# Final feed-forward group: one more four-chunk block on the token-row path with its own turn timing, plus the low-half products of the last output chunks

A Trainium2 kernel in Tile, reviewed for correctness before it was run.

## The reference

~~~python
import jax, jax.numpy as jnp
from jax import lax
import numpy as np
D_MODEL = 2048
BATCH = 1
SEQ = 256
DEPTH = 1
N_META = 16
BLOCK = 128
PAD = BLOCK - N_META
EPS = 1e-6
MASK_VALUE = -1e30
FOX_HEADS = 8
FOX_HEAD_DIM = D_MODEL // 16
FOX_WIDTH = FOX_HEADS * FOX_HEAD_DIM
GLA_HEADS = 4
GLA_KEY_WIDTH = D_MODEL // 2
GLA_VAL_WIDTH = D_MODEL
GLA_DK = GLA_KEY_WIDTH // GLA_HEADS
GLA_DV = GLA_VAL_WIDTH // GLA_HEADS
GLA_RANK = 16
GLA_TAU = 16.0
GLA_CHUNK = 64
D_FF = 4 * D_MODEL
SPLITS = (FOX_WIDTH, FOX_WIDTH, FOX_WIDTH, FOX_HEADS,
          GLA_KEY_WIDTH, GLA_KEY_WIDTH, GLA_VAL_WIDTH, GLA_VAL_WIDTH, GLA_RANK,
          D_MODEL, D_MODEL)
D_IN_PROJ = 3 * FOX_WIDTH + FOX_HEADS + 2 * GLA_KEY_WIDTH + 2 * GLA_VAL_WIDTH + GLA_RANK + 2 * D_MODEL
kernel_name = "fox_gla_gated_hybrid_block"
def rmsnorm(x, g):
    xf = x.astype(jnp.float32)
    y = xf * lax.rsqrt(jnp.mean(xf * xf, axis=-1, keepdims=True) + EPS)
    return (y * g.astype(jnp.float32)).astype(x.dtype)
def split_heads(t, h):
    b, l, _ = t.shape
    return t.reshape(b, l, h, -1).transpose(0, 2, 1, 3)
def forgetting_attention(q, k, v, f_logit, b_forget):
    B, L, _ = q.shape
    Lp = L + PAD
    pad4 = ((0, 0), (0, 0), (PAD, 0), (0, 0))
    qh = jnp.pad(split_heads(q, FOX_HEADS), pad4)
    kh = jnp.pad(split_heads(k, FOX_HEADS), pad4)
    vh = jnp.pad(split_heads(v, FOX_HEADS), pad4)
    log_f = jax.nn.log_sigmoid((f_logit + b_forget).astype(jnp.float32))
    log_f = jnp.pad(log_f.transpose(0, 2, 1), ((0, 0), (0, 0), (PAD, 0)))
    c = jnp.cumsum(log_f, axis=-1)
    scale = FOX_HEAD_DIM ** -0.5
    pos = np.arange(Lp)
    outs = []
    for i in range(Lp // BLOCK):
        q0, q1 = i * BLOCK, (i + 1) * BLOCK
        s = jnp.einsum('bhqd,bhkd->bhqk', qh[:, :, q0:q1], kh[:, :, :q1],
                       preferred_element_type=jnp.float32) * scale
        s = s + c[:, :, q0:q1, None] - c[:, :, None, :q1]
        mask = (pos[None, :q1] <= pos[q0:q1, None]) & (pos[None, :q1] >= PAD)
        s = jnp.where(mask, s, MASK_VALUE)
        p = jax.nn.softmax(s, axis=-1)
        outs.append(jnp.einsum('bhqk,bhkd->bhqd', p.astype(vh.dtype), vh[:, :, :q1]))
    o = jnp.concatenate(outs, axis=2)[:, :, PAD:]
    return o.transpose(0, 2, 1, 3).reshape(B, L, FOX_WIDTH)
def gated_linear_attention(q, k, v, g):
    B, L, _ = q.shape
    Lp = L + PAD
    N, C = Lp // GLA_CHUNK, GLA_CHUNK
    def chunks(t):
        t = jnp.pad(t.astype(jnp.float32), ((0, 0), (PAD, 0), (0, 0)))
        return t.reshape(B, N, C, GLA_HEADS, -1).transpose(0, 3, 1, 2, 4)
    qc = chunks(q) * (GLA_DK ** -0.5)
    kc, vc, gc = chunks(k), chunks(v), chunks(g)
    b = jnp.cumsum(gc, axis=3)
    b_last = b[:, :, :, -1:]
    q_dec = qc * jnp.exp(b)
    k_inv = kc * jnp.exp(-b)
    k_end = kc * jnp.exp(b_last - b)
    causal = np.tril(np.ones((C, C), dtype=bool))
    a = jnp.where(causal, jnp.einsum('bhnck,bhnsk->bhncs', q_dec, k_inv), 0.0)
    o_intra = jnp.einsum('bhncs,bhnsv->bhncv', a, vc)
    def step(S, inp):
        qd, ke, vv, dl = inp
        o = jnp.einsum('bhck,bhkv->bhcv', qd, S)
        S = S * dl[..., None] + jnp.einsum('bhck,bhcv->bhkv', ke, vv)
        return S, o
    S0 = jnp.zeros((B, GLA_HEADS, GLA_DK, GLA_DV), jnp.float32)
    xs = (jnp.moveaxis(q_dec, 2, 0), jnp.moveaxis(k_end, 2, 0), jnp.moveaxis(vc, 2, 0),
          jnp.moveaxis(jnp.exp(b_last[:, :, :, 0]), 2, 0))
    _, o_inter = lax.scan(step, S0, xs)
    o = o_intra + jnp.moveaxis(o_inter, 0, 2)
    return o.transpose(0, 2, 3, 1, 4).reshape(B, Lp, GLA_VAL_WIDTH)[:, PAD:]
def head_rmsnorm(o, g):
    B, L, _ = o.shape
    oh = o.reshape(B, L, GLA_HEADS, GLA_DV)
    oh = oh * lax.rsqrt(jnp.mean(oh * oh, axis=-1, keepdims=True) + EPS)
    return oh.reshape(B, L, GLA_VAL_WIDTH) * g.astype(jnp.float32)
def hybrid_mixer(xn, w_in, b_forget, w_alpha2, b_alpha, gla_norm_g, w_o_fox, w_o_gla, w_out):
    proj = xn @ w_in
    split_points = np.cumsum(SPLITS)[:-1].tolist()
    (fq, fk, fv, ff, gq, gk, gv, gr, ga, gate_fox, gate_gla) = jnp.split(proj, split_points, axis=-1)
    o_fox = forgetting_attention(fq, fk, fv, ff, b_forget)
    g_log = jax.nn.log_sigmoid((ga @ w_alpha2 + b_alpha).astype(jnp.float32)) / GLA_TAU
    o_gla = gated_linear_attention(gq, gk, gv, g_log)
    o_gla = (head_rmsnorm(o_gla, gla_norm_g) * jax.nn.silu(gr.astype(jnp.float32))).astype(xn.dtype)
    y = jax.nn.sigmoid(gate_fox) * (o_fox @ w_o_fox) + jax.nn.sigmoid(gate_gla) * (o_gla @ w_o_gla)
    return y @ w_out
def squared_relu_mlp(xn, w1, w2):
    return jnp.square(jax.nn.relu(xn @ w1)) @ w2
def setup_inputs(seed: int = 0) -> dict:
    key = jax.random.key(seed)
    ks = jax.random.split(key, 16)
    nrm = lambda k, shape, fan_in: jax.random.normal(k, shape, jnp.float32) * (fan_in ** -0.5)
    gain = lambda k, shape: 1.0 + 0.02 * jax.random.normal(k, shape, jnp.float32)
    return {
        "x": jax.random.normal(ks[0], (BATCH, SEQ, D_MODEL), jnp.float32),
        "meta_tokens": jax.random.normal(ks[1], (N_META, D_MODEL), jnp.float32),
        "norm_mix_g": gain(ks[2], (DEPTH, D_MODEL)),
        "w_in": nrm(ks[3], (DEPTH, D_MODEL, D_IN_PROJ), D_MODEL),
        "b_forget": jax.random.uniform(ks[4], (DEPTH, FOX_HEADS), jnp.float32, 1.0, 5.0),
        "w_alpha2": nrm(ks[5], (DEPTH, GLA_RANK, GLA_KEY_WIDTH), GLA_RANK),
        "b_alpha": 0.01 * jax.random.normal(ks[6], (DEPTH, GLA_KEY_WIDTH), jnp.float32),
        "gla_norm_g": gain(ks[7], (DEPTH, GLA_VAL_WIDTH)),
        "w_o_fox": nrm(ks[8], (DEPTH, FOX_WIDTH, D_MODEL), FOX_WIDTH),
        "w_o_gla": nrm(ks[9], (DEPTH, GLA_VAL_WIDTH, D_MODEL), GLA_VAL_WIDTH),
        "w_out": nrm(ks[10], (DEPTH, D_MODEL, D_MODEL), D_MODEL),
        "norm_mlp_g": gain(ks[11], (DEPTH, D_MODEL)),
        "w_ff1": nrm(ks[12], (DEPTH, D_MODEL, D_FF), D_MODEL),
        "w_ff2": nrm(ks[13], (DEPTH, D_FF, D_MODEL), D_FF),
        "final_norm_g": gain(ks[14], (D_MODEL,)),
    }
def reference(x, meta_tokens, norm_mix_g, w_in, b_forget, w_alpha2, b_alpha, gla_norm_g,
              w_o_fox, w_o_gla, w_out, norm_mlp_g, w_ff1, w_ff2, final_norm_g):
    B = x.shape[0]
    meta = jnp.broadcast_to(meta_tokens[None].astype(x.dtype), (B, N_META, D_MODEL))
    h = jnp.concatenate([meta, x], axis=1)
    for l in range(DEPTH):
        h = h + hybrid_mixer(rmsnorm(h, norm_mix_g[l]), w_in[l], b_forget[l], w_alpha2[l],
                             b_alpha[l], gla_norm_g[l], w_o_fox[l], w_o_gla[l], w_out[l])
        h = h + squared_relu_mlp(rmsnorm(h, norm_mlp_g[l]), w_ff1[l], w_ff2[l])
    return rmsnorm(h, final_norm_g)[:, N_META:]
_drawn_inputs = setup_inputs
def setup_inputs(seed=0):
    import zlib
    import numpy as np
    out = dict(_drawn_inputs(seed))
    spreads = {}
    factors = {'norm_mix_g': 3.667,
     'b_alpha': 8.0,
     'gla_norm_g': 8.0,
     'norm_mlp_g': 11.643,
     'final_norm_g': 7.759}
    for name, (base, spread) in spreads.items():
        noise = np.random.default_rng([zlib.crc32(name.encode()), seed]).standard_normal(out[name].shape)
        drawn = base * np.exp(spread * noise) if base else spread * noise
        out[name] = __import__('jax').numpy.asarray(drawn.astype(out[name].dtype))
    for name, factor in factors.items():
        out[name] = (out[name] * factor).astype(out[name].dtype)
    return out
~~~

## The kernel before

This version passed the check below.

Parts that the change does not touch are left out, as marked.

~~~python
from contextlib import ExitStack, nullcontext
import concourse.bass as bass
import concourse.tile as tile
from concourse import mybir
from concourse._compat import with_exitstack
F32 = mybir.dt.float32
F32R = mybir.dt.float32r
BF16 = mybir.dt.bfloat16
I32 = mybir.dt.int32
AF = mybir.ActivationFunctionType
ALU = mybir.AluOpType
AX = mybir.AxisListType
PSUM = bass.MemoryType.PSUM
P = 128
D = 2048
KT = D // P
NM = 16
NT = 256
NA = NM + NT
EPS = 1e-6
FOX_H, FOX_D = 8, 128
GLA_H, GLA_DK, GLA_DV = 4, 256, 512
C = 64
K0 = NM + C
D_FF = 8192
NG = 4
MASKED = -1e30
BIG = 3.0e38
RAW = 5
NL = 4
O_FQ, O_FK, O_FV, O_FF = 0, 1024, 2048, 3072
O_GQ, O_GK, O_GV, O_GR = 3080, 4104, 5128, 7176
O_GA, O_GF, O_GG = 9224, 9240, 11288
def stream():
# ... lines 35 to 50 left out
    s += [("out", 128 * j, 0) for j in range(KT)]
    for g in range(NG):
        s += [("ff1", 2048 * g + 128 * j, 0) for j in range(KT)]
        s += [("ff2", 128 * j, 2048 * g) for j in range(KT)]
    return s
@with_exitstack
def trunk(ctx: ExitStack, tc: tile.TileContext, hT, w_small, w_all, consts, w_alpha2, out):
# ... lines 58 to 62 left out
    const = ctx.enter_context(tc.tile_pool(name="const", bufs=1))
    keep = ctx.enter_context(tc.tile_pool(name="keep", bufs=1))
    wp = ctx.enter_context(tc.tile_pool(name="wp", bufs=5))
    tmp = ctx.enter_context(tc.tile_pool(name="tmp", bufs=2))
    dram = ctx.enter_context(tc.tile_pool(name="dram", bufs=1, space=bass.MemoryType.DRAM))
    pg = ctx.enter_context(tc.tile_pool(name="pg", bufs=3, space=PSUM))
    px = ctx.enter_context(tc.tile_pool(name="px", bufs=5, space=PSUM))
    cum = ExitStack()
    lin = cum.enter_context(tc.tile_pool(name="lin", bufs=1))
    def bank(pool, s):
        return pool.tile([P, 512], F32, tag="bank", name=nm(s))
    waiting = []
    def later(n, fn):
        waiting.append([n, fn])
    def issued():
        for e in list(waiting):
# ... lines 79 to 86 left out
    HK = KT // 2
    def pair(meta=False, low=False):
        n = HK * P
        w = wp.tile([P, 2 * n + 64], F32R, tag="w", name=nm("w"))
        a, b = (0, 20) if meta else (56, 56) if low else (24, 24)
        return [w[:, at : at + n].rearrange("p (k m) -> p k m", m=P) for at in (a, n + b)]
    def weight_half(c, i, hi=None, meta=False, low=False):
        raw = wp.tile([P, HK * P], F32, tag="raw", name=nm("raw"), bufs=RAW)
        upper, lo = pair(meta, low)
        if hi is None:
            hi = upper
        def step(k0, n):
# ... lines 99 to 105 left out
        return hi, lo, step
    def next_weights(keep_hi=None, meta=False, low=False):
        c = chunk[0]
        chunk[0] += 1
        parts = []
        for i in range(2):
            hi, lo, step = weight_half(c, i, None if keep_hi is None else keep_hi[:, HK * i : HK * (i + 1), :], meta, low)
            copied = step(0, HK)
            parts.append((hi, lo))
        made(copied)
        return lambda k: (parts[k // HK][0][:, k % HK, :], parts[k // HK][1][:, k % HK, :])
    behind = []
    def made(copied):
        for e in list(behind):
            e[0] -= 1
            if e[0] <= 0:
                behind.remove(e)
                with tc.issue_after(copied):
                    e[1]()
    def wide_weights(c0, q):
        k0 = 4 * q
        parts = []
        for i in range(2):
            raw = wp.tile([P, HK * P], F32, tag="raw", name=nm("raw"), bufs=RAW)
# ... lines 130 to 135 left out
            nc.vector.tensor_tensor(lo, r, hi.bitcast(F32), op=ALU.subtract)
            parts.append([t.rearrange("p k c m -> p k (c m)") for t in (hi, lo)])
        made(copied)
        return lambda k: tuple(t[:, k % 2, :] for t in parts[k % 4 // 2])
    def steps(ap):
        return ap.rearrange("p (i a e) -> p a i e", a=4, e=4)
    def row(x):
        return x.rearrange("p o t -> p (o t)")
    def mac2(ps, hi, lo, x, first, last):
        nc.tensor.matmul(steps(ps), hi, steps(row(x)), start=first, stop=False)
        nc.tensor.matmul(steps(ps[:, 0:NT]), lo, steps(x[:, 0, :]), start=False, stop=last)
    def mac3(ps, hi, lo, k, first, last):
        if hi is not None:
            nc.tensor.matmul(steps(ps[:, X_LO]), hi, steps(x_lo[:, k]), start=first, stop=False, skip_group_check=True)
        if lo is not None:
            nc.tensor.matmul(steps(ps[:, 0:NA]), lo, steps(x_hi[:, k]), start=False, stop=last and hi is None, skip_group_check=True)
        if hi is not None:
            nc.tensor.matmul(steps(ps[:, 0:NA]), hi, steps(x_hi[:, k]), start=False, stop=last, skip_group_check=True)
    def gemm2(w, x, k0=0, nk=KT, pool=None):
        ps = bank(pool or pg, "ps")
        for k in range(nk):
# ... lines 157 to 168 left out
    def join(ps):
        b = tmp.tile([P, NM], F32, tag="join", name=nm("join"))
        nc.scalar.copy(b, ps[:, NA : NA + NM])
        nc.vector.tensor_tensor(ps[:, 0:NM], ps[:, 0:NM], b, op=ALU.add)
    def total(ps, t=None):
        b = tmp.tile([P, NT], F32, tag="evb", name=nm("evb"), bufs=1)
        nc.scalar.copy(b, ps[:, NT:512])
        if t is None:
            t = tmp.tile([P, NT], F32, tag="evt", name=nm("evt"), bufs=4)
# ... lines 178 to 182 left out
    def split(pool, tag, src, bufs=None):
        kw = {} if bufs is None else {"bufs": bufs}
        hi = pool.tile(list(src.shape), F32R, tag=tag + "h", name=nm(tag + "h"), **kw)
        lo = pool.tile(list(src.shape), F32R, tag=tag + "l", name=nm(tag + "l"), **kw)
# ... lines 187 to 192 left out
    ones_r = const.tile([P, NA], F32R, name="ones")
# ... lines 194 to 196 left out
    def halves(n):
        return [scratch[0].tile([P, NA], F32R, tag=t, name=nm(t), bufs=1)[:, 0:n] for t in ("csh", "csl")]
    def root_of_sums(y, ps, part, v, scale):
        hi, lo = halves(y.shape[-1])
        split_to(hi, lo, part)
        nc.tensor.matmul(ps, ones_r[:, 0:P], hi, start=True, stop=False)
        nc.tensor.matmul(ps, ones_r[:, 0:P], lo, start=False, stop=True)
        root(y, ps, v, part, scale)
    def root(y, ps, v, r, scale):
        nc.vector.tensor_scalar(v, ps, scale, EPS, op0=ALU.mult, op1=ALU.add)
        nc.vector.tensor_scalar(r.bitcast(I32), v.bitcast(I32), 1, None, op0=ALU.logical_shift_right)
        nc.vector.tensor_scalar(y.bitcast(I32), r.bitcast(I32), -1.0, 1597463007.0, op0=ALU.mult, op1=ALU.add)
        for _ in range(3):
# ... lines 210 to 212 left out
    def operand(pool, name, nk=KT, at=0, **kw):
        t = pool.tile([P, at + nk * 2 * NT], F32R, name=nm(name), **kw)
        return t[:, at:].rearrange("p (k o t) -> p k o t", o=2, t=NT)
    h = keep.tile([P, KT, NA + 3], F32, name="h")
    ROW = 576
    x_row = keep.tile([P, 0 + KT * ROW + 24], F32R, tag="s1", name="x")[:, 0 : 0 + KT * ROW].rearrange(
# ... lines 219 to 221 left out
    X_LO = slice(NM, NM + NA)
    cons = const.tile([P, 425], F32, name="cons")
    ident, scan = cons[:, 0:P], cons[:, P : P + NA]
    ggn, ba, bf = cons[:, 400:416], cons[:, 416:424], cons[:, 424:425]
    room = keep.tile([P, KT * 2 * NT + 64], F32, tag="s2", name="room")
# ... lines 227 to 240 left out
    NF = 7
# ... lines 242 to 246 left out
    def first_weights(c0, n, k0):
        raw = wp.tile([P, HK * P], F32, tag="raw", name=nm("raw"), bufs=RAW)
# ... lines 249 to 267 left out
    stages = {}
    def load_stage(s, part):
        c0, n = ((0, 4), (4, 3))[part]
        w = first_weights(c0, n, 2 * s)
        stages.setdefault(s, []).append(w)
        return w[2](0, n) if s else w[2]
    load_a, load_b = load_stage(0, 0), load_stage(0, 1)
# ... lines 275 to 278 left out
    for cols in (NT, NT, NT, NT):
        nc.tensor.matmul(warm[:, 0:cols], ones[:, 0:P], ones[:, 0:cols], start=True, stop=True)
    for s in range(1, 3):
        load_h(nc.sync, 2 * s, 2)
        load_stage(s, 0)
        load_stage(s, 1)
    for s in range(KT // 2):
# ... lines 286 to 307 left out
        at = [(w[0][:, c], w[1][:, c]) for w, n in ((wa, 4), (wb, 3)) for c in range(n)]
        def products(c, k, part):
            hi, lo = at[c][0][:, k % 2, :], at[c][1][:, k % 2, :]
            ps, st, sp = first_ps[c], k == 0, k == KT - 1
            if c == NF - 1:
                mac3(ps, hi if part == 0 else None, lo if part else None, k, st, sp and part == 1)
            elif part == 0:
                nc.tensor.matmul(steps(ps), hi, steps(row(x[:, k])), start=st, stop=False)
            else:
                nc.tensor.matmul(steps(ps[:, 0:NT]), lo, steps(x[:, k, 0]), start=False, stop=sp)
        if s < KT // 2 - 1:
            groups = [range(4), range(4, NF)] if s else [range(2), range(2, 4), range(4, NF)]
            order = [(c, 2 * s + kk, part) for g in groups for kk in range(2) for part in range(2) for c in g]
        else:
            order = [(c, 2 * s + kk, part) for c in range(NF) for kk in range(2) for part in range(2)]
        for o in order:
            products(*o)
# ... lines 325 to 337 left out
    for i in range(2):
        w = pair(meta=True)[0]
        nc.gpsimd.memset(w.bitcast(F32), 0.0)
        ws = wsm[:, HK * i : HK * (i + 1), :]
        nc.scalar.copy(w[:, :, 0:40], ws)
        nc.vector.tensor_tensor(w[:, :, 64:104], ws, w[:, :, 0:40].bitcast(F32), op=ALU.subtract)
        small.append(w)
    rb = keep.tile([P, NA], F32, tag="rb", name="rb")
    def norm1():
        root_of_sums(rb, bank(px, "prb")[:, 0:NA], acc[:, 0, :], acc[:, 1, :], 1.0 / D)
    rbt = rb[:, NM:NA]
    ga = lin.tile([P, NA], F32R, name="ga")
# ... lines 350 to 352 left out
    eb_all = lin.tile([P, 8, NT], F32, name="eb_all")
    ends = lin.tile([P, 8, 5], F32, name="ends")
    en_all = lin.tile([P, 8, NA], F32, name="en_all")
    def decays(hd):
# ... lines 357 to 362 left out
        for i in range(2):
            b = ba[:, 2 * hd + i : 2 * hd + i + 1]
            z = pz[i][:, 0:NA]
            nc.tensor.matmul(z, wst[:, P * i : P * (i + 1)], ga, start=True, stop=True)
            nc.scalar.activation(za[:, i, :], z, AF.Abs, bias=b)
            nc.vector.tensor_scalar(zm[:, i, :], z, b, 0.0, op0=ALU.add, op1=ALU.min)
# ... lines 369 to 374 left out
        e, half = ends[:, two, :], tmp.tile([P, 2, 4], F32, tag="half", name=nm("half"))
        nc.vector.tensor_scalar(half, za[:, :, C - 1 : 4 * C : C], 0.5, None, op0=ALU.mult)
        nc.vector.tensor_tensor(e[:, :, 1:4], half[:, :, 0:3], half[:, :, 1:4], op=ALU.add)
        nc.vector.tensor_tensor(e[:, :, 4:5], e[:, :, 2:3], e[:, :, 3:4], op=ALU.add)
# ... lines 379 to 388 left out
    fdram = dram.tile([1, FOX_H * NA], F32, name="fdram")
# ... lines 390 to 401 left out
    def og_tile():
        if not og_box:
            og_box.append(operand(keep, "og", at=56, tag="s2"))
        return og_box[0]
    def gla_gates(ts):
        sg = att.tile([P, 4, NT], F32, tag="sg", name=nm("sg"))
        for i in range(4):
            t = ts[i] if ts else total(gemm2(next_weights(), x))
            nc.vector.tensor_tensor(t, t, rbt, op=ALU.mult)
            nc.scalar.activation(sg[:, i, :], t, AF.Sigmoid)
            nc.vector.tensor_tensor(sg[:, i, :], sg[:, i, :], t, op=ALU.mult)
        return sg
    def padded(pool, name, cols, dtype=F32):
        t = pool.tile([P, cols], dtype, name=name)
# ... lines 416 to 418 left out
    NB = NA - 4 * C
# ... lines 420 to 423 left out
    v0 = [lin.tile([P, GLA_DV], F32R, name=n) for n in ("v0h", "v0l")]
    own = lin.tile([C, 4, NB], F32, name="own")
# ... lines 426 to 430 left out
    def gla_head(hd, sg, ready=None):
        eb, en, end = (t[:, 2 * hd : 2 * hd + 2, :] for t in (eb_all, en_all, ends))
        kx = att.tile([P, 2, 2, 3 * C], F32, tag="kx", name=nm("kx"))
        kz = att.tile([P, 2, 4, NB], F32, tag="kz", name=nm("kz"))
        qx = att.tile([P, 2, 2 * NT - 6 * NB], F32, tag="qx", name=nm("qx"))
# ... lines 436 to 443 left out
        if ready:
            ps = gemm_all(next_weights(meta=True))
            keys(0, ready[1])
            keys(1, ps)
        else:
            for i in range(2):
                keys(i, gemm_all(next_weights(meta=True)))
        for i in range(2):
            t = ready[0][:, i, :] if ready else total(gemm2(next_weights(), x))
            for q, n, at in ((0, Q1, 0), (Q1, Q3, NT)):
                nc.vector.scalar_tensor_tensor(qx[:, i, at : at + n], t[:, q : q + n], GLA_DK ** -0.5,
# ... lines 455 to 485 left out
        v1 = att.tile([P, GLA_DV], F32, tag="v1", name=nm("v1"))
        vz = att.tile([P, P], F32, tag="vz", name=nm("vz"))
        pv = []
        def turn(i, vT):
            if not pv:
                pv.extend(bank(px, s) for s in ("p0", "p1"))
# ... lines 492 to 500 left out
        for i in range(4):
            ps = gemm_all(next_weights(meta=True))
            vT = tmp.tile([P, NA], F32, tag="vT", name=nm("vT"))
            nc.vector.tensor_tensor(vT, ps[:, 0:NA], rb, op=ALU.mult)
            nc.gpsimd.tensor_copy(vg[:, NB * i : NB * (i + 1)], vT[:, 4 * C :])
            later(2 - i % 2 if hd else 1, lambda i=i, vT=vT: turn(i, vT))
        oT = att.tile([P, 4, NT], F32, tag="oT", name=nm("oT"))
        so = att.tile([P, 4, NT], F32, tag="so", name=nm("so"))
        rg = so[:, 2, :]
        st = {}
        def outputs():
            a0 = split(att, "a0", at0)
            cz = so[:, 3, 0 : 4 * NB]
            pos = [bank(px, "po") for _ in range(2)]
            parts = [(slice(P * n, P * (n + 1)), pos[n // 2][:, NT * (n % 2) : NT * (n % 2 + 1)], n % 2) for n in range(4)]
            for v, o, j in parts:
                for n, (e, b) in enumerate(((v0[0], a0[0]), (v0[0], a0[1]), (v0[1], a0[0]))):
                    nc.tensor.matmul(o, e[:, v], b, start=(j == 0 and n == 0), stop=False, skip_group_check=True)
            pz = bank(px, "po")[:, 0 : 4 * NB]
            nc.tensor.matmul(pz, vz, az, start=True, stop=True)
            nc.scalar.copy(cz, pz)
            for v, o, j in parts:
                nc.tensor.matmul(o[:, Q1:], v1[:, v], at1, start=False, stop=True, skip_group_check=True)
            for i, po in enumerate(pos):
                pj = po.rearrange("p (j t) -> p j t", t=NT)
# ... lines 526 to 542 left out
        later(3, sums)
        if sg is None:
            sg = gla_gates(None)
            st["sg"] = sg
            scale()
# ... lines 548 to 550 left out
    att = cum.enter_context(tc.tile_pool(name="att", bufs=1, reuse_waits="tile"))
    join(first_ps[NF - 1])
    ts = [total(ps) for ps in first_ps[0:4]]
    qd0 = att.tile([P, 4, NT], F32, tag="so", name=nm("qd"))[:, 0:2, :]
# ... lines 555 to 557 left out
    for k in range(KT):
        if k == HK:
            norm1()
        w = small[k // HK][:, k % HK, :]
        mac3(ps, w, None, k, k == 0, k == KT - 1)
    join(ps)
    nc.scalar.copy(both[0:40], ps[64:104, 0:NA])
# ... lines 565 to 576 left out
    for hd in range(GLA_H):
        later(1 + 3 * hd, lambda hd=hd: with_table(decays, hd))
    later(3 * GLA_H - 1, lambda: with_table(forget))
    gla_head(0, sg0, (qd0, first_ps[NF - 1]))
    for hd in range(1, GLA_H):
        gla_head(hd, None)
    flush()
    og = og_tile()
    cum.close()
    branches = ExitStack()
    late = branches.enter_context(tc.tile_pool(name="late", bufs=1, reuse_waits="tile"))
    of = operand(late, "of", FOX_H, at=24)
    negc = late.tile([P, FOX_H, NA], F32, name="negc")
    nc.gpsimd.dma_start(negc.rearrange("p h t -> p (h t)"), fdram.to_broadcast([P, FOX_H * NA]))
    fox = ExitStack()
    att = fox.enter_context(tc.tile_pool(name="fox", bufs=2, reuse_waits="tile"))
    BL = ((0, NM + P, 0), (1, NA, NM + P))
    NC = P // NM
# ... lines 595 to 602 left out
    def fox_head(hd):
        fk = att.tile([P, NA], F32, tag="fk", name=nm("fk"))
        fq = att.tile([P, NT], F32, tag="fq", name=nm("fq"))
        ps = gemm_all(next_weights(meta=True))
        nc.vector.tensor_tensor(fk, ps[:, 0:NA], rb, op=ALU.mult)
        t = total(gemm2(next_weights(), x))
        nc.vector.scalar_tensor_tensor(fq, t, FOX_D ** -0.5, rbt, op0=ALU.mult, op1=ALU.mult)
        fks, fqs = split(att, "fks", fk, 1), split(att, "fqs", fq[:, P:], 1)
        pr_ = att.tile([P, 416], F32, tag="pr", name=nm("pr"))
        st = att.tile([P, 8], F32, tag="st", name=nm("st"))
        nc0 = att.tile([P, NM + P], F32, tag="nc0", name=nm("nc0"), bufs=1)
# ... lines 614 to 617 left out
        def scores():
            pq = bank(px, "pq")
            for b, n, at0 in BL:
                s = pq[:, at0 : at0 + n]
                if b == 0:
                    nc.tensor.matmul(s, fq[:, 0:P], fk[:, 0:n], start=True, stop=True)
                else:
                    three(s, fqs, fks, True, True)
                pp = pr_[:, at0 : at0 + n]
                nc.vector.tensor_tensor_reduce(pp, s, nc0 if b == 0 else negc[:, hd, :], -1.0, BIG, op0=ALU.add, op1=ALU.min,
# ... lines 628 to 631 left out
            for b, n, at0 in BL:
                pp = pr_[:, at0 : at0 + n]
                nc.vector.tensor_scalar(pp, pp, st[:, 4 + b : 5 + b], None, op0=ALU.mult)
        later(1, scores)
        ps = gemm_all(next_weights(meta=True))
        vT = tmp.tile([P, NA], F32, tag="vT", name=nm("vT"))
        nc.vector.tensor_tensor(vT, ps[:, 0:NA], rb, op=ALU.mult)
        va, pa = [], []
        vb = att.tile([P, P], F32, tag="vb", name=nm("vb"))
        pT = att.tile([P, P], F32, tag="pT", name=nm("pT"))
        four = hd % 4
        if four == 0:
            corner["v"], corner["p"], corner["o"] = (att.tile([P, 4, 2, NM], F32, tag=t, name=nm(t), bufs=1)
# ... lines 645 to 654 left out
        def turn_p():
            pt = bank(px, "pt")
            q1 = NM + P
            for c, at0 in ((0, P), (1, q1 + 2 * P)):
                nc.gpsimd.tensor_copy(pgr[:, four, c, :], pr_[:, at0 : at0 + NM])
            nc.tensor.transpose(pt[:, 0:P], pr_[:, q1 + P : q1 + 2 * P], ident)
            nc.tensor.transpose(pt[:, P : 2 * P], pr_[:, 0:P], ident)
            nc.tensor.transpose(pt[:, 2 * P : 3 * P], pr_[:, q1 : q1 + P], ident)
            nc.scalar.copy(pT, pt[:, 0:P])
            pa.extend(split(att, "pa", pt[:, P : 3 * P], 1))
        def out_v():
            po = bank(px, "pof")
            three(po[:, 0:NT], va, pa, True, False)
            nc.tensor.matmul(po[:, P:NT], vb, pT, start=False, stop=True)
            nc.scalar.copy(of[:, hd, 0, :], po[:, 0:NT])
            nc.vector.tensor_tensor(of[:, hd, 1, :], po[:, 0:NT], of[:, hd, 0, :].bitcast(F32),
                                    op=ALU.subtract)
            nc.scalar.copy(og4[:, four], corners(po[:, 0:NT]))
        def out_corners():
# ... lines 674 to 678 left out
            nc.vector.tensor_tensor(pz.rearrange("p (b q) -> p b q", q=NM), same,
                                    pu[:, 2 * P - NM : 2 * P].unsqueeze(1).to_broadcast([P, NC, NM]), op=ALU.mult)
            later(1, lambda: fill_corners(pu, vz, pz))
        def fill_corners(pu, vz, pz):
            nc.tensor.matmul(pu[:, 2 * P : 3 * P], vz, pz, start=True, stop=True)
            nc.vector.tensor_tensor(og4, og4, pu[:, 2 * P : 3 * P].rearrange("p (h c q) -> p h c q", c=2, q=NM),
                                    op=ALU.add)
# ... lines 686 to 693 left out
    for hd in range(FOX_H):
        fox_head(hd)
    def gate():
        t = total(gemm2(next_weights(), x))
        nc.gpsimd.tensor_tensor(t, t, rbt, op=ALU.mult)
        s = late.tile([P, NT], F32, tag="gate", name=nm("gate"), bufs=6)
        nc.scalar.activation(s, t, AF.Sigmoid)
        return s
    ahead = [gate() for _ in range(4)]
    flush()
    fox.close()
    mix = ExitStack()
    yf = mix.enter_context(tc.tile_pool(name="mix", bufs=1, reuse_waits="tile")).tile([P, KT, NT], F32, name="yf")
    for j0 in range(0, KT, 2):
        gates = ahead if j0 == 0 else [gate() for _ in range(4)]
        w = next_weights()
        for j in range(2):
            t = total(gemm2(w, of, k0=8 * j, nk=8))
            nc.vector.tensor_tensor(gates[2 * j], gates[2 * j], t, op=ALU.mult)
        for j in range(2):
            t = total(gemm2(next_weights(), og))
            nc.vector.tensor_tensor(t, gates[2 * j + 1], t, op=ALU.mult)
            nc.vector.tensor_tensor(yf[:, j0 + j, :], gates[2 * j], t, op=ALU.add)
    y = operand(keep, "y", at=16, tag="s1")
    for j in range(KT):
        split_to(y[:, j, 0, :], y[:, j, 1, :], yf[:, j, :])
    mix.close()
    branches.close()
    gat = ctx.enter_context(tc.tile_pool(name="gat", bufs=2, reuse_waits="tile"))
    scratch[0] = gat
    ht = h[:, :, NM:NA]
    x2 = operand(keep, "x2", at=24, tag="s2")
    def square_sum(j, acc):
        if j == 0:
            nc.scalar.activation(acc, ht[:, j, :], AF.Square)
        else:
            sq = gat.tile([P, NT], F32, tag="hsq", name=nm("hsq"))
            nc.scalar.activation(sq, ht[:, j, :], AF.Square)
            nc.gpsimd.tensor_tensor(acc, acc, sq, op=ALU.add)
    def add_residual(j, ps):
        b = tmp.tile([P, NT], F32, tag="evb", name=nm("evb"), bufs=1)
        nc.scalar.copy(b, ps[:, NT:512])
        nc.vector.tensor_tensor(ht[:, j, :], ps[:, 0:NT], ht[:, j, :], op=ALU.add)
        nc.vector.tensor_tensor(ht[:, j, :], ht[:, j, :], b, op=ALU.add)
    acc2 = gat.tile([P, NT], F32, tag="acc", name="acc2", bufs=1)
    for j in range(KT):
        add_residual(j, gemm2(next_weights(), y))
        nc.scalar.activation(x2[:, j, 0, :], ht[:, j, :], AF.Identity, scale=gain(1, j))
        nc.vector.scalar_tensor_tensor(x2[:, j, 1, :], ht[:, j, :], gain(1, j),
                                       x2[:, j, 0, :].bitcast(F32), op0=ALU.mult, op1=ALU.subtract)
        square_sum(j, acc2)
    r2 = gat.tile([P, 2], F32, name="r2", bufs=1)
    r2b = keep.tile([P, NT], F32, tag="rb", name="r2b")
    parts = gat.tile([P, 2 * NT + 64], F32R, name="parts", bufs=1)[:, 48 : 48 + 2 * NT]
    unit = gat.tile([P, 2 * NT + 64], F32R, name="unit", bufs=1)[:, 0 : 0 + 2 * NT]
    nc.gpsimd.memset(unit.bitcast(F32), 1.0)
    def norm2():
        hi, lo = parts[:, 0:NT], parts[:, NT:]
        split_to(hi, lo, acc2)
        v = gat.tile([P, 2], F32, name="r2v", bufs=1)
        for t in range(2):
            ps = bank(pg, "pn")
            for n, part in enumerate((hi, lo)):
                nc.tensor.matmul(steps(ps), part[:, P * t : P * t + P], steps(unit), start=(n == 0), stop=(n == 1))
            nc.vector.tensor_copy(v[:, t : t + 1], ps[:, 0:1])
        root(r2, v, v, gat.tile([P, 2], F32, name="r2r", bufs=1), 1.0 / D)
    def spread():
        line = dram.tile([1, NT], F32, name="line")
        for t in range(2):
            nc.sync.dma_start(line[:, P * t : P * t + P].rearrange("o p -> p o"), r2[:, t : t + 1])
        for q in range(4):
            cols = slice(64 * q, 64 * q + 64)
            nc.sync.dma_start(r2b[:, cols], line[:, cols].to_broadcast([P, 64]))
    def relu2(a, f, ps):
        t = total(ps)
        nc.vector.scalar_tensor_tensor(t, t, 0.0, r2b, op0=ALU.max, op1=ALU.mult)
        s = gat.tile([P, NT], F32, tag="hsq", name=nm("asq"))
        nc.vector.tensor_tensor(s, t, t, op=ALU.mult)
        split_to(a[:, f, 0, :], a[:, f, 1, :], s)
    def token_rows(x, n, between=None):
        pts = [[bank(px, "pt") for _ in range(2)] for _ in range(n)]
        for i, q in [(i, q) for i in range(n) for q in range(3)] + [(i, 3) for i in range(n)]:
            w = wide_weights(chunk[0] + 4 * i, q)
            for k in range(4 * q, 4 * q + 4):
                hi, lo = w(k)
                for t, ps in enumerate(pts[i]):
                    xh, xl = (x[:, k, o, P * t : P * t + P] for o in range(2))
                    nc.tensor.matmul(steps(ps), xh, steps(hi), start=(k == 0), stop=False)
                    nc.tensor.matmul(steps(ps), xh, steps(lo), start=False, stop=False)
                    nc.tensor.matmul(steps(ps), xl, steps(hi), start=False, stop=(k == KT - 1))
                if between and k == 9:
                    between()
        chunk[0] += 4 * n
        issued()
        return pts
    def turn(rows, then):
        both = gat.tile([P, KT * P], F32, tag="o", name=nm("turn"))
        for t, r in enumerate(rows):
            nc.vector.transpose(both[:, 0:1024].rearrange("p (i t j r) -> p t i j r", i=4, t=2, r=32)[:, t],
                                r().rearrange("p (j i s) -> p i j s", i=4, s=32))
        back = both[:, 1024:]
        there = dram.tile([P, 1024], F32, tag="there", name=nm("there"), bufs=2)
        def away():
            for c in range(4):
                nc.scalar.dma_start(there.rearrange("(i s) (c e) -> c s i e", i=4, c=4)[c],
                                    both[32 * c : 32 * c + 32, 0:1024].rearrange("s (i e) -> s i e", i=4))
        behind.append([5, away])
        behind.append([6, lambda: nc.scalar.dma_start(back, there)])
        behind.append([7, lambda: then(back.rearrange("p (c t j r) -> p j t c r", c=4, t=2, r=32))])
    def hidden(a, b, pt):
        u = gat.tile([P, 2, 512], F32, tag="u", name=nm("u"), bufs=1)
        def part(t):
            nc.scalar.activation(u[:, t, :], pt[t], AF.Relu, scale=r2[:, t : t + 1])
            nc.scalar.activation(u[:, t, :], u[:, t, :], AF.Square)
            return u[:, t, :]
        def parts(back):
            for t in range(2):
                hi, lo = (a[:, 4 * b : 4 * b + 4, o, P * t : P * t + P].rearrange("p j (c r) -> p j c r", r=32)
                          for o in range(2))
                split_to(hi, lo, back[:, :, t])
        turn([lambda t=t: part(t) for t in range(2)], parts)
    rows = gat.tile([P, 2, D], F32, name="rows", bufs=1)
    def gathered(g, b, pt):
        rs = [rows[:, t, 512 * b : 512 * b + 512] for t in range(2)]
        for r, ps in zip(rs, pt):
            if g == 0:
                nc.scalar.copy(r, ps)
            else:
                nc.vector.tensor_tensor(r, ps, r, op=ALU.add)
        if g < NG - 2:
            return
        def add(back):
            for j in range(4 * b, 4 * b + 4):
                r = ht[:, j, :].rearrange("p (t c r) -> p t c r", t=2, r=32)
                nc.gpsimd.tensor_tensor(r, r, back[:, j - 4 * b], op=ALU.add)
        turn([lambda r=r: r for r in rs], add)
    def normed(j):
        square_sum(j, acc)
        nc.scalar.activation(ht[:, j, :], ht[:, j, :], AF.Identity, scale=gain(2, j))
        if j == 0:
            tc.keep_in_program_order(nc.scalar.preload_act_table_set("natural_log_exp_and_others"))
    acc = gat.tile([P, NT], F32, tag="acc", name="acc3", bufs=1)
    for g in range(NG):
        a = operand(keep, "a", at=48, tag="s1")
        if g == 1:
            spread()
        for b in range(2 if g == NG - 1 else 4):
            hidden(a, b, *token_rows(x2, 1, norm2 if (g, b) == (0, 0) else None))
        for b0, n in () if g == NG - 1 else ((0, 2), (2, 1), (3, 1)):
            for b, pt in enumerate(token_rows(a, n), b0):
                gathered(g, b, pt)
    for f in range(8, KT):
        relu2(a, f, gemm2(next_weights(low=True), x2))
    for j in range(KT - NL):
        add_residual(j, gemm2(next_weights(low=True), a))
        normed(j)
    whi = keep.tile([P, 8 + NL * KT * P + 56], F32R, tag="s2", name="whi_last")[:, 40 : 40 + NL * KT * P].rearrange(
        "p (n k m) -> p n k m", k=KT, m=P)
    ends = []
    def lower(n):
        j, ps = KT - NL + n, bank(pg if n < 2 else px, "ps")
        w = next_weights(whi[:, n], low=True)
        for k in range(KT):
            nc.tensor.matmul(steps(ps[:, 0:NT]), w(k)[1], steps(a[:, k, 0, :]), start=(k == 0), stop=(k == KT - 1))
        ends.append((j, w, ps))
    def half(t0, between, within=None):
        tok = slice(t0, t0 + P)
        sqs = []
        for n in range(NL):
            if t0 == 0:
                lower(n)
            j, w, ps = ends[n]
            for k in range(KT):
                if within and n == NL - 1 and k == 4:
                    ahead = within()
                elif not (within and n == NL - 1 and k > 4):
                    ahead = None
                with tc.issue_after(ahead) if ahead else nullcontext():
                    nc.tensor.matmul(ps[:, NT:], w(k)[0], a[:, k, :, tok], start=(k == 0), stop=(k == KT - 1))
            between[n]()
            if t0 == 0:
                nc.vector.tensor_tensor(ht[:, j, :], ps[:, 0:NT], ht[:, j, :], op=ALU.add)
            for t in (ps[:, NT : NT + P], ps[:, NT + P :]):
                nc.vector.tensor_tensor(ht[:, j, tok], t, ht[:, j, tok], op=ALU.add)
            sq = gat.tile([P, P], F32, tag="sq", name=nm("sq"), bufs=4)
            nc.scalar.activation(sq, ht[:, j, tok], AF.Square)
            nc.scalar.activation(ht[:, j, tok], ht[:, j, tok], AF.Identity, scale=gain(2, j))
            if n < NL - 2:
                nc.gpsimd.tensor_tensor(acc[:, tok], acc[:, tok], sq, op=ALU.add)
            else:
                sqs.append(sq)
        return sqs
    pn = [bank(px, "pn3") for _ in range(2)]
    eps = gat.tile([P, 1], F32, name="eps", bufs=1)
    nc.gpsimd.memset(eps, EPS)
    box = {}
    def row(i, sqs):
        tok = slice(P * i, P * (i + 1))
        sums = pn[i][:, 0:P]
        parts = [acc[:, tok], *sqs]
        for n, part in enumerate(parts):
            mm = nc.tensor.matmul(sums, ones[:, 0:P], part, start=(n == 0), stop=(n == len(parts) - 1))
        v, y, r = (gat.tile([P, P], F32, tag=t, name=nm(t)) for t in ("fv", "fy", "fr"))
        nc.scalar.activation(y, sums, AF.Ln, scale=1.0 / D, bias=eps)
        nc.scalar.activation(y, y, AF.Exp, scale=-0.5)
        nc.vector.tensor_scalar(v, sums, 1.0 / D, EPS, op0=ALU.mult, op1=ALU.add)
        nc.vector.tensor_tensor(r, y, y, op=ALU.mult)
        nc.vector.scalar_tensor_tensor(r, r, -0.5, v, op0=ALU.mult, op1=ALU.mult)
        def last(out):
            nc.vector.scalar_tensor_tensor(out, r, 1.5, y, op0=ALU.add, op1=ALU.mult)
            return out
        box[i] = last
        return mm.ins
    def finish(i):
        tok = slice(P * i, P * (i + 1))
        r_ps = box[i](pn[i][:, P : 2 * P])
        r_sb = box[i](gat.tile([P, P], F32, tag="r", name=nm("r_half")))
        o = gat.tile([P, KT, P], F32, tag="o", name=nm("o"))
        def scale(eng, j0, n, r):
            js = slice(j0, j0 + n)
            eng.tensor_tensor(o[:, js, :], ht[:, js, tok], r.unsqueeze(1).to_broadcast([P, n, P]), op=ALU.mult)
        def store(queue, j0, n):
            queue.dma_start(out[i][:, j0 : j0 + n, :], o[:, j0 : j0 + n, :])
        if i == 0:
            for eng, j0, r in ((nc.gpsimd, 8, r_sb), (nc.vector, 0, r_ps)):
                scale(eng, j0, 4, r)
                if j0 == 0:
                    store(nc.sync, j0, 4)
                scale(eng, j0 + 4, 4, r)
                store(nc.sync, j0 + 4 if j0 == 0 else j0, 4 if j0 == 0 else 8)
        else:
            for j0, n in ((11, 2), (13, 3)):
                scale(nc.gpsimd, j0, n, r_sb)
                store(nc.sync, j0, n)
            for j0, n in ((0, 2), (2, 4), (6, 5)):
                scale(nc.vector, j0, n, r_ps)
                store(nc.scalar, j0, n)
    none = lambda: None
    sqs = half(0, [none] * NL)
    sqs1 = half(P, [lambda: box.update(mm=row(0, sqs))] + [none] * (NL - 1), lambda: (finish(0), box["mm"])[1])
    row(1, sqs1)
    finish(1)
def kernel(**inputs):
    import numpy as np
    import concourse.bacc as bacc
    from concourse.bass_utils import run_bass_kernel_spmd
    a = {k: np.asarray(v, order="C") for k, v in inputs.items()}
    f32 = np.float32
    def tiled(v):
        return np.ascontiguousarray(v.reshape(-1, P).T)
    def kxm(w):
        k, m = w.shape
        return w.reshape(k // P, P, m).transpose(1, 0, 2)
    w_in = a["w_in"][0]
    mats = {"in": w_in, "out": a["w_out"][0], "fox": a["w_o_fox"][0], "gla": a["w_o_gla"][0],
            "ff1": a["w_ff1"][0], "ff2": a["w_ff2"][0]}
    blocks = stream()
    w_all = np.empty((len(blocks), P, D), f32)
    for i, (name, c, r) in enumerate(blocks):
# ... lines 953 to 979 left out
    args = [nc.dram_tensor(f"{k}_dram", v.shape, mybir.dt.from_np(v.dtype), kind="ExternalInput").ap()
            for k, v in arrays.items()]
    out = nc.dram_tensor("out_dram", (2, P, KT, P), F32, kind="ExternalOutput").ap()
    with tile.TileContext(nc, schedule_with_timeline_sim=True) as tc:
        trunk(tc, *args, out)
    r = run_bass_kernel_spmd(nc, [{f"{k}_dram": v for k, v in arrays.items()}], core_ids=[0])
# ... lines 986 to 988 left out
~~~

## The change

In the last feed-forward group, hidden chunks 8 to 11 move from the per-chunk `relu2(gemm2(...))` path to the token-row path, which uses the weights as the wide moving operand. Only chunks 12 to 15 stay on the per-chunk path. The transposing round trip through DRAM takes a `slot` argument, so that the third block's activations are back before the second projection begins. The low-half products in `lower` use plain access patterns and the ordinary weight placement.

~~~diff
--- before.py
+++ after.py
@@ -785,9 +785,9 @@
                     between()
         chunk[0] += 4 * n
         issued()
         return pts
-    def turn(rows, then):
+    def turn(rows, then, slot=5):
         both = gat.tile([P, KT * P], F32, tag="o", name=nm("turn"))
         for t, r in enumerate(rows):
             nc.vector.transpose(both[:, 0:1024].rearrange("p (i t j r) -> p t i j r", i=4, t=2, r=32)[:, t],
                                 r().rearrange("p (j i s) -> p i j s", i=4, s=32))
@@ -796,12 +796,12 @@
         def away():
             for c in range(4):
                 nc.scalar.dma_start(there.rearrange("(i s) (c e) -> c s i e", i=4, c=4)[c],
                                     both[32 * c : 32 * c + 32, 0:1024].rearrange("s (i e) -> s i e", i=4))
-        behind.append([5, away])
-        behind.append([6, lambda: nc.scalar.dma_start(back, there)])
-        behind.append([7, lambda: then(back.rearrange("p (c t j r) -> p j t c r", c=4, t=2, r=32))])
-    def hidden(a, b, pt):
+        behind.append([slot, away])
+        behind.append([slot + 1, lambda: nc.scalar.dma_start(back, there)])
+        behind.append([slot + 2, lambda: then(back.rearrange("p (c t j r) -> p j t c r", c=4, t=2, r=32))])
+    def hidden(a, b, pt, slot):
         u = gat.tile([P, 2, 512], F32, tag="u", name=nm("u"), bufs=1)
         def part(t):
             nc.scalar.activation(u[:, t, :], pt[t], AF.Relu, scale=r2[:, t : t + 1])
             nc.scalar.activation(u[:, t, :], u[:, t, :], AF.Square)
@@ -810,9 +810,9 @@
             for t in range(2):
                 hi, lo = (a[:, 4 * b : 4 * b + 4, o, P * t : P * t + P].rearrange("p j (c r) -> p j c r", r=32)
                           for o in range(2))
                 split_to(hi, lo, back[:, :, t])
-        turn([lambda t=t: part(t) for t in range(2)], parts)
+        turn([lambda t=t: part(t) for t in range(2)], parts, slot)
     rows = gat.tile([P, 2, D], F32, name="rows", bufs=1)
     def gathered(g, b, pt):
         rs = [rows[:, t, 512 * b : 512 * b + 512] for t in range(2)]
         for r, ps in zip(rs, pt):
@@ -836,14 +836,14 @@
     for g in range(NG):
         a = operand(keep, "a", at=48, tag="s1")
         if g == 1:
             spread()
-        for b in range(2 if g == NG - 1 else 4):
-            hidden(a, b, *token_rows(x2, 1, norm2 if (g, b) == (0, 0) else None))
+        for b in range(3 if g == NG - 1 else 4):
+            hidden(a, b, *token_rows(x2, 1, norm2 if (g, b) == (0, 0) else None), 3 if (g, b) == (NG - 1, 2) else 5)
         for b0, n in () if g == NG - 1 else ((0, 2), (2, 1), (3, 1)):
             for b, pt in enumerate(token_rows(a, n), b0):
                 gathered(g, b, pt)
-    for f in range(8, KT):
+    for f in range(12, KT):
         relu2(a, f, gemm2(next_weights(low=True), x2))
     for j in range(KT - NL):
         add_residual(j, gemm2(next_weights(low=True), a))
         normed(j)
@@ -851,11 +851,11 @@
         "p (n k m) -> p n k m", k=KT, m=P)
     ends = []
     def lower(n):
         j, ps = KT - NL + n, bank(pg if n < 2 else px, "ps")
-        w = next_weights(whi[:, n], low=True)
+        w = next_weights(whi[:, n])
         for k in range(KT):
-            nc.tensor.matmul(steps(ps[:, 0:NT]), w(k)[1], steps(a[:, k, 0, :]), start=(k == 0), stop=(k == KT - 1))
+            nc.tensor.matmul(ps[:, 0:NT], w(k)[1], a[:, k, 0, :], start=(k == 0), stop=(k == KT - 1))
         ends.append((j, w, ps))
     def half(t0, between, within=None):
         tok = slice(t0, t0 + P)
         sqs = []
~~~

## The check

The check is the build for the chip, then a run in the instruction-level simulator with its race detector on. The run must end, and the outputs must be finite and agree with the reference within bounds. The ways it can end:

A. it passes
B. a data race: two accesses to the same memory (SBUF, PSUM or DRAM) that nothing orders, a PSUM bank conflict among them
C. a semaphore race: a wait that different increments can meet, or an increment or clear that is not ordered with a wait and can change what the wait sees
D. deadlock or hang: instructions wait on each other for ever, whether the build finds the cycle, the simulator stops, or the run times out
E. NaN or inf turns up in an output or on the way
F. wrong values: finite, but they differ from the reference by more than the check allows
G. a read of memory that was never written or still holds another tile's data, or an access out of bounds
H. the build refuses the kernel: no space, an operand or instruction that the hardware rules do not allow, or a check of the builder such as low-precision accumulation
I. the chip stops the program with an error

## The review, before the run

**Turn timing in the last group (most at risk).** `turn` queues three callbacks in `behind`, and each `made(copied)` counts every entry down by one. `wide_weights` and `next_weights` each call `made` once, and `token_rows(x2, 1)` makes four wide calls.
- Block 0 registers 5, 6, 7. Block 1's four calls leave 1, 2, 3, which fire on the first three calls of block 2.
- Block 1 registers 5, 6, 7. Block 2's four calls leave 1, 2, 3, which fire at f = 12, 13, 14.
- Block 2 registers 3, 4, 5. `away` fires at f = 14 and the load back at f = 15. `parts` fires on the fifth call, inside `next_weights(low=True)` for j = 0.

In `add_residual(j, gemm2(next_weights(low=True), a))` the weights argument is evaluated first. The `split_to` into `a[:, 8:12]` is therefore traced before the first matmul that reads `a`, and Tile sees a true read-after-write. With slot 5, `parts` would fire at j = 2, after two chunks had read `a`. The value 3 is the largest that works, and it leaves no margin. No entry remains in `behind` after j = 0.

**Coverage of `a`.** Blocks 0, 1 and 2 write chunks 0–3, 4–7 and 8–11. `range(12, KT)` writes 12–15. Nothing is missing or written twice.

**Weight stream.** The chunk counter moves 3·4 + 4 = 16, the same total as 2·4 + 8. The wide path already reads ff1 chunks of earlier groups from `w_all`. Its "p k c m" rearrangement fits the ordinary chunk layout. The host packing loop is not shown, so this rests on that evidence.

**Reused buffers.**
- `both` (tag "o", two slots): block 2 takes block 0's slot. Block 0's last reader was traced on block 2's third weight call, before block 2's `turn`. `finish(0)` and `finish(1)` take the slots of blocks 1 and 2, whose callbacks have all fired.
- `there` (in DRAM): first writes come at f = 12 for block 1 and f = 14 for block 2, in creation order. Block 0's read back precedes both.
- `u` (one slot): the transposes of one block read it before the next block writes it, under Tile's dependencies.
- `whi` takes tag "s2" from `x2`. The last reader of `x2` is still the f = 15 product.

**PSUM.** The third block takes two more `px` banks in rotation out of five, and `relu2` stays on `pg`. The two `pn3` banks and two late `ps` banks still fit. In `lower`, `ps[:, 0:NT]` finishes its group before `ps[:, NT:]` starts in the same bank. The second start clears written-bits, not data, as the Trainium skill's PSUM page says, so the first sum survives.

**Deadlock.** `issue_after(copied)` adds edges only to an earlier weight copy. The j = 0 copies need slots released by f products that read only `x2`, so nothing waits on `parts` in a circle. The away and back DMAs depend on earlier transposes.

**`lower`.** `steps` permutes output and moving columns alike, so removing it from both sides gives the same sums. `half` already uses unpermuted patterns on the same operands. Dropping `low=True` moves the lo half from offset n + 56 to n + 24 in a tile of 2n + 64 columns, which is in bounds. The hi half still goes to `whi[:, n]`.

**Numerics.** The wide path forms xh·hi, xh·lo and xl·hi, the same three products as `mac2`. Relu with `scale=r2` followed by Square equals the `r2b` path. `r2` was finished in group 0 and is not overwritten. Relu and Square are filler functions, and the table preload comes later, in `normed(0)`.

**Call form.** `token_rows(x2, 1)` returns one pair, so `hidden(a, b, *..., 3)` binds `slot` correctly. `gathered` keeps the default of 5.

The place that deserves the least trust is `slot` 3, because it meets the j = 0 read exactly. The count closes.

Chances: A 89%, B 2%, C 1%, D 2%, E 0.5%, F 3%, G 1%, H 1%, I 0.5%.

Forecast: A

## The result

The version passed the check.

## An earlier try

An earlier version of this change read memory that it had not written, or went out of bounds:

~~~text
RuntimeError: Attempt to read data for sbuf tensor a_1804_12872 (id: 1538) accessed memory that's potentially conflicting with
  - a_1639_11653 (line 214, id: 1397)
~~~

From that version to this one:

~~~diff
--- before.py
+++ after.py
@@ -832,19 +832,19 @@
         nc.scalar.activation(ht[:, j, :], ht[:, j, :], AF.Identity, scale=gain(2, j))
         if j == 0:
             tc.keep_in_program_order(nc.scalar.preload_act_table_set("natural_log_exp_and_others"))
     acc = gat.tile([P, NT], F32, tag="acc", name="acc3", bufs=1)
     for g in range(NG):
         a = operand(keep, "a", at=48, tag="s1")
         if g == 1:
             spread()
         for b in range(3 if g == NG - 1 else 4):
-            hidden(a, b, *token_rows(x2, 1, norm2 if (g, b) == (0, 0) else None), 4 if (g, b) == (NG - 1, 2) else 5)
+            hidden(a, b, *token_rows(x2, 1, norm2 if (g, b) == (0, 0) else None), 3 if (g, b) == (NG - 1, 2) else 5)
         for b0, n in () if g == NG - 1 else ((0, 2), (2, 1), (3, 1)):
             for b, pt in enumerate(token_rows(a, n), b0):
                 gathered(g, b, pt)
     for f in range(12, KT):
         relu2(a, f, gemm2(next_weights(low=True), x2))
     for j in range(KT - NL):
         add_residual(j, gemm2(next_weights(low=True), a))
         normed(j)
     whi = keep.tile([P, 8 + NL * KT * P + 56], F32R, tag="s2", name="whi_last")[:, 40 : 40 + NL * KT * P].rearrange(
~~~

## Which parts matter

Each of these was run through the same check:

- the change without its part at lines 855 to 857 (from `w = next_weights(whi[:, n], low=True)`) of the kernel before: passed the check

## Why

**The tightest place: the third block's write to `a[:, 8:12]`.** `turn` puts three callbacks into `behind`. Each later call of `made(copied)` counts every entry down by one and runs those that reach zero. `wide_weights` and `next_weights` each call `made` once.

The third block of the last group enters `slot`, `slot + 1` and `slot + 2`, after its own four wide calls have passed. The next calls are f = 12, 13, 14, 15 and then j = 0. With `slot` 3, `away` runs on the third (f = 14), the load into `back` on the fourth (f = 15) and `then`, which is `parts`, on the fifth (j = 0).

In `add_residual(j, gemm2(next_weights(low=True), a))` the weights are an argument of `gemm2`. Python therefore runs `made`, and with it the `split_to` into `a`, before the first matmul on `a` is traced. Tile then sees a write followed by a read and orders them.

**The slip that breaks it was run.** The earlier try differs from this version only in 4 for 3. Its `parts` runs on the sixth call, j = 1. The products of j = 0 were traced before any write to chunks 8 to 11 of that tile, so there was no write for the read to depend on.

The tile `a` takes tag "s1" again in every group, and the error reports a read of `a_1804_12872` conflicting with `a_1639_11653`, an earlier tile. By the count, 5 would be worse: `parts` would run at j = 2 (not run).

**Block 1 in the same stretch.** Its entries 5, 6, 7 fall to 1, 2, 3 during block 2's four wide calls and run at f = 12, 13 and 14. Its chunks 4 to 7 are traced well before j = 0.

**Coverage.** Three blocks write chunks 0 to 11 and `range(12, KT)` writes 12 to 15. The weight counter moves 3·4 + 4 = 16, as 2·4 + 8 did. Three blocks with `range(8, KT)` left in place would write four chunks twice and push the weight stream four blocks on (not run).

**Reused buffers.** `both` has two slots, so block 2 takes block 0's. Block 0's callbacks run on the first three wide calls of block 2, before block 2's `turn` is traced. The load of `back` from `there` depends on the `away` stores through Tile.

**`lower`.** The matmul now uses plain patterns on both output and moving operand, where before `steps` permuted both alike; the sums are the same. Dropping `low=True` moves the low half from column n + 56 to n + 24. With n = 1024 it ends at 2072 of 2112 columns.

The change without this part also passed, so the rest passes with either form. A `steps` dropped from one side only would put sums in wrong columns (not run).

**What is not settled.** The runs show 4 failing and 3 passing; 1, 2 and 5 were not run. They do not show how close the values lie to the bounds. Nor do they show how long the tensor engine waits at j = 0 for the DRAM round trip, or whether either part saves time.

## On a chip

The third block's activations go to DRAM and back, and the page "DMA: Bandwidth & Descriptors" of the Trainium skill says that only the full completion increment shows that a transfer has landed; that ordering rests on waits which Tile generates and which are not printed here. Whether f = 14 to j = 0 hides those transfers on a chip rests on nothing shown.

## The review in hindsight

The review was right, and the deciding step was the count of `made` calls: "`away` fires at f = 14 and the load back at f = 15. `parts` fires on the fifth call". It joined this to the fact that "the weights argument is evaluated first", which places the write ahead of the j = 0 read in trace order.

It also called 3 "the largest that works" with "no margin". The earlier try with 4 bears that out exactly. The review worked only the value 5 aloud; the value 4 follows from the same count, with `parts` on the sixth call, j = 1.

One real flaw lies in the chances. It named `slot` as the least trusted place, yet gave F 3% and G 1%. A value too large there leaves chunks 8 to 11 of a reused tile unwritten when they are read. The simulator refuses these matmuls' read of bytes that still belong to an earlier tile, so it would be reported as G before any value could be compared.

Its checks of coverage, of the weight stream and of `lower` agree with the passing run, and for `lower` with the run that left that part out.

## What to carry to other kernels

When callbacks are released by a countdown of later calls, recount the calls whenever work moves between paths, and find the exact call on which the producer is traced relative to the first consumer. Check argument evaluation order too: here the write is traced inside the argument of the call that reads it. If the producer is traced after the consumer and nothing earlier wrote those bytes of the tile, Tile has no write to order the read against, and a tile that takes over a used slot is then read while its bytes still belong to the earlier tile.
